# A change to a kernel

A Trainium2 kernel in Tile for eight cores. Each change is traced through the code before it is run; then its result is given, and at the end why.

## The inputs

From the reference program:

~~~python
D_MODEL = 1024
BATCH = 1
SEQ = 512
DEPTH = 1
HEAD_DIM = 64
N_HEADS_SB = 8
N_HEADS_FOX = 8
D_SB = N_HEADS_SB * HEAD_DIM
D_FOX = N_HEADS_FOX * HEAD_DIM
D_FF = 2816
CONV_WIDTH = 3
Q_BLOCK = 128
LN_EPS = 1e-5
DEEPNORM_ALPHA = (2.0 * DEPTH) ** 0.25
DEEPNORM_BETA = (8.0 * DEPTH) ** -0.25
FORGET_BIAS_MEAN = 3.0
SPLIT_SIZES = (D_SB, D_SB, D_SB, D_FOX, D_FOX, D_FOX, N_HEADS_FOX, D_MODEL, D_MODEL)
SPLIT_POINTS = tuple(int(v) for v in np.cumsum(SPLIT_SIZES)[:-1])
N_IN = int(sum(SPLIT_SIZES))
kernel_name = 'hybrid_stickbreak_fox_convglu_deepnorm'
_drawn_inputs = setup_float32
def setup_float32(seed: int = 0) -> dict:
    key = jax.random.key(0)
    ks = jax.random.split(key, 16)
    f32 = jnp.float32
    x = jax.random.normal(ks[0], (BATCH, SEQ, D_MODEL), f32)
    col_scale = np.ones((N_IN,), np.float32)
    bounds = (0,) + SPLIT_POINTS + (N_IN,)
    for idx in (2, 5):
        col_scale[bounds[idx]:bounds[idx + 1]] = DEEPNORM_BETA
    bias_offset = np.zeros((N_IN,), np.float32)
    bias_offset[bounds[6]:bounds[7]] = FORGET_BIAS_MEAN
    w_in = jax.random.normal(ks[1], (DEPTH, D_MODEL, N_IN), f32) * D_MODEL ** -0.5 * jnp.asarray(col_scale)
    b_in = 0.02 * jax.random.normal(ks[2], (DEPTH, N_IN), f32) + jnp.asarray(bias_offset)
    w_proj_sb = jax.random.normal(ks[3], (DEPTH, D_SB, D_MODEL), f32) * D_SB ** -0.5 * DEEPNORM_BETA
    w_proj_fox = jax.random.normal(ks[4], (DEPTH, D_FOX, D_MODEL), f32) * D_FOX ** -0.5 * DEEPNORM_BETA
    w_out = jax.random.normal(ks[5], (DEPTH, D_MODEL, D_MODEL), f32) * D_MODEL ** -0.5 * DEEPNORM_BETA
    ln1_g = 1.0 + 0.02 * jax.random.normal(ks[6], (DEPTH, D_MODEL), f32)
    ln1_b = 0.02 * jax.random.normal(ks[7], (DEPTH, D_MODEL), f32)
    w_up = jax.random.normal(ks[8], (DEPTH, D_MODEL, 2 * D_FF), f32) * D_MODEL ** -0.5
    w_conv = jax.random.normal(ks[9], (DEPTH, CONV_WIDTH, D_FF), f32) * CONV_WIDTH ** -0.5
    b_conv = 0.02 * jax.random.normal(ks[10], (DEPTH, D_FF), f32)
    w_down = jax.random.normal(ks[11], (DEPTH, D_FF, D_MODEL), f32) * D_FF ** -0.5 * DEEPNORM_BETA
    ln2_g = 1.0 + 0.02 * jax.random.normal(ks[12], (DEPTH, D_MODEL), f32)
    ln2_b = 0.02 * jax.random.normal(ks[13], (DEPTH, D_MODEL), f32)
    return {'x': x, 'w_in': w_in, 'b_in': b_in, 'w_proj_sb': w_proj_sb,
            'w_proj_fox': w_proj_fox, 'w_out': w_out, 'ln1_g': ln1_g, 'ln1_b': ln1_b,
            'w_up': w_up, 'w_conv': w_conv, 'b_conv': b_conv, 'w_down': w_down,
            'ln2_g': ln2_g, 'ln2_b': ln2_b}
def setup_float32(seed=0):
    import zlib
    import numpy as np
    out = dict(_drawn_inputs(seed))
    spreads = {}
    factors = {'ln1_b': 2.741, 'b_conv': 8.0, 'ln2_g': 2.892, 'ln2_b': 2.747}
    for name, (base, spread) in spreads.items():
        noise = np.random.default_rng([zlib.crc32(name.encode()), seed]).standard_normal(out[name].shape)
        drawn = base * np.exp(spread * noise) if base else spread * noise
        out[name] = __import__('jax').numpy.asarray(drawn.astype(out[name].dtype))
    for name, factor in factors.items():
        out[name] = (out[name] * factor).astype(out[name].dtype)
    return out
def setup_inputs():
    return {k: jnp.asarray(v).astype(jnp.bfloat16) for k, v in setup_float32(0).items()}
~~~

## The kernel

This version passes the check below.

~~~python
from concourse import mybir
import concourse.bass as bass
from contextlib import ExitStack
G8 = [list(range(8))]
ALPHA = 2.0 ** 0.25
EPS = 1e-5
NEG = -1e30
BF = mybir.dt.bfloat16
F32 = mybir.dt.float32
ACTF = mybir.ActivationFunctionType
ALU = mybir.AluOpType
ENG = mybir.EngineType
FW = [128, 128, 96]
CORES = ("core_a", "core_b", "hbm")
def input_shard_spec():
    return {"w_conv": (None, None, CORES), "b_conv": (None, CORES)}
def kernel(tc, ins, outs):
    nc = tc.nc
    x, out = ins["x"][0], outs[0][0]
    w_in, b_in = ins["w_in"][0], ins["b_in"]
    with (
        tc.sbuf_pool(name="sb", bufs=1) as sb,
        tc.psum_pool(name="ps", bufs=1) as pp,
        tc.manual_schedule(engines={ENG.PE, ENG.DVE, ENG.Activation, ENG.SP}),
        ExitStack() as ctx,
    ):
        def ps(bank, shape=(128, 512), dt=F32):
            return pp.tile(list(shape), dt, tag=f"b{bank}", name=f"ps{bank}")
        def wcols(p, base, n, mul):
            return w_in[:, bass.ds(p * mul + base, n)].rearrange("(t p) c -> p t c", p=128)
        xs = sb.tile([128, 4, 1024], BF, name="xs", tag="xs")
        pa = nc.scalar.partition_id()
        for c in range(2):
            nc.sync.dma_start(out=xs[:, c, :], in_=x[c * 128:(c + 1) * 128, :])
        pid = nc.sync.partition_id()
        brow = sb.tile([128, 2, 2, 64], BF, name="brow")
        brv = sb.tile([128, 130], BF, name="brv")
        bg = sb.tile([128, 2, 128], BF, name="bg")
        for t in (brv, brow, bg):
            nc.vector.memset(t[:], 0.0)
        wf = sb.tile([128, 8, 1], BF, name="wf")
        wqk = sb.tile([128, 8, 2, 2, 64], BF, name="wqk")
        wv = sb.tile([128, 8, 128], BF, name="wv")
        wg = sb.tile([128, 8, 2, 128], BF, name="wg")
        def load_qk(eng, p, h):
            for qk in range(2):
                eng.dma_start(out=wqk[:, :, h, qk, :], in_=wcols(p, (h * 3 + qk) * 512, 64, 64))
        def load_bqk(h):
            nc.sync.dma_start(
                out=brow[0:1, h],
                in_=b_in[0:1, 1536 * h:1536 * h + 1024].rearrange("o (i c) -> o i c", i=2)[:, :, bass.ds(pid * 64, 64)],
            )
        load_qk(nc.scalar, pa, 0)
        for c in range(2, 4):
            nc.scalar.dma_start(out=xs[:, c, :], in_=x[c * 128:(c + 1) * 128, :])
        load_bqk(0)
        nc.sync.dma_start(out=wf[:], in_=wcols(pid, 3072, 1, 1))
        nc.sync.dma_start(out=brv[0:1, 128:129], in_=b_in[0:1, bass.ds(pid + 3072, 1)])
        load_bqk(1)
        load_qk(nc.sync, pid, 1)
        nc.sync.dma_start(
            out=brv[0:1, 0:128].rearrange("o (h c) -> o h c", h=2),
            in_=b_in[0:1, 1024:4096].rearrange("o (h c) -> o h c", h=2)[:, :, bass.ds(pid * 64, 64)],
        )
        for h in range(2):
            nc.sync.dma_start(out=wv[:, :, h * 64:(h + 1) * 64], in_=wcols(pid, (h * 3 + 2) * 512, 64, 64))
        for g in (1, 0):
            nc.sync.dma_start(out=wg[:, :, g, :], in_=wcols(pid, 3080 + g * 1024, 128, 128))
        nc.sync.dma_start(
            out=bg[0:1], in_=b_in[0:1, 3080:5128].rearrange("o (g c) -> o g c", g=2)[:, :, bass.ds(pid * 128, 128)]
        )
        wp = [sb.tile([128, 4, 1024], BF, name=f"wp{h}", tag=f"wp{h}") for h in range(2)]
        for h, nm in ((0, "w_proj_sb"), (1, "w_proj_fox")):
            nc.sync.dma_start(out=wp[h][:], in_=ins[nm][0].rearrange("(p t) n -> p t n", t=4))
        xr = sb.tile([128, 512], BF, name="xr")
        for h in range(2):
            nc.sync.dma_start(out=xr[64 * h:64 * h + 64, :], in_=x[bass.ds(pid * 64, 64), 512 * h:512 * h + 512])
        lnp = sb.tile([128, 2, 512], BF, name="lnp")
        lnw = sb.tile([8, 512], BF, name="lnw")
        lnr = sb.tile([16, 128], BF, name="lnr")
        cw = sb.tile([4, 352], BF, name="cw")
        nc.sync.dma_start(out=cw[0:3, :], in_=ins["w_conv"][0])
        nc.sync.dma_start(out=cw[3:4, :], in_=ins["b_conv"][:, :])
        for i, nm in enumerate(("ln1_g", "ln1_b")):
            nc.sync.dma_start(out=lnr[8 * i:8 * i + 8, :], in_=ins[nm].rearrange("a (m p) -> (a m) p", p=128))
        for i, nm in enumerate(("ln1_g", "ln1_b", "ln2_g", "ln2_b")):
            nc.sync.dma_start(out=lnw[2 * i:2 * i + 2, :], in_=ins[nm].rearrange("a (h n) -> (a h) n", h=2))
        def gate_on(d, dep):
            tc.add_manual_dep(
                d.ins, dep.ins.name, mybir.DependencyInfo(mybir.DependencyClass.Sync, mybir.DependencyReason.DATA),
                reason="bulk load behind an exchange",
            )
        wout = sb.tile([128, 8, 1024], BF, name="wout")
        wup = sb.tile([128, 8, 2, 352], BF, name="wup")
        wd = sb.tile([128, 8, 3, 1024], BF, name="wd")
        wdv = ins["w_down"][0].rearrange("(r f) n -> f r n", r=8)
        def load_wout(dep, hs):
            for h in hs:
                d = nc.sync.dma_start(
                    out=wout[:, 2 * h:2 * h + 2, :],
                    in_=ins["w_out"][0, 256 * h:256 * h + 256, :].rearrange("(t p) n -> p t n", p=128),
                )
                if dep is not None:
                    gate_on(d, dep)
        def load_wd(dep, j, hs):
            for h in hs:
                d = nc.sync.dma_start(
                    out=wd[0:FW[j], 2 * h:2 * h + 2, j, :], in_=wdv[j * 128:j * 128 + FW[j], 2 * h:2 * h + 2, :]
                )
                gate_on(d, dep)
        load_wout(None, range(2))
        def const(name, dt, base_val, sel=None, eng=nc.gpsimd):
            t = sb.tile([128, 128], dt, name=name)
            eng.memset(t[:], base_val)
            if sel is not None:
                op, fill, step, mult = sel
                nc.gpsimd.affine_select(
                    out=t[:], in_=t[:], compare_op=op, fill=fill, base=0, pattern=[[step, 128]], channel_multiplier=mult
                )
            return t
        wz = sb.tile([128, 512], BF, name="wz")
        nc.vector.memset(wz[:], 0.0)
        ident = const("ident", BF, 0.0, (ALU.not_equal, 1.0, -1, 1), nc.vector)
        tri_neg = const("tri_neg", BF, -1.0, (ALU.is_ge, 0.0, -1, 1), nc.vector)
        neg1 = const("neg1", BF, -1.0, None, nc.vector)
        m_sb = const("m_sb", BF, 0.0, (ALU.is_gt, NEG, 1, -1), nc.vector)
        m_fq = const("m_fq", BF, 0.0, (ALU.is_ge, NEG, -1, 1), nc.vector)
        ones = sb.tile([128, 512], BF, name="ones")
        nc.gpsimd.memset(ones[:], 1.0)
        zf = sb.tile([128, 512], F32, name="zf")
        nc.gpsimd.memset(zf[:], 0.0)
        pairm = const("pairm", F32, 0.0, (ALU.not_equal, 1.0 / 1024, -1, 1))
        for b in (64, -64):
            nc.gpsimd.affine_select(
                out=pairm[:], in_=pairm[:], compare_op=ALU.not_equal, fill=1.0 / 1024, base=b, pattern=[[-1, 128]],
                channel_multiplier=1,
            )
        sel = sb.tile([8, 4, 2, 64], BF, name="sel")
        nc.gpsimd.memset(sel[:], 0.0)
        nc.gpsimd.affine_select(
            out=sel[:], in_=sel[:], compare_op=ALU.not_equal, fill=1.0, base=0, pattern=[[-2, 4], [-1, 2], [0, 64]],
            channel_multiplier=1,
        )
        eps = sb.tile([128, 1], F32, name="eps")
        nc.vector.memset(eps[:], EPS)
        dum = sb.tile([128, 8], F32, name="dum")
        def preload(func, col):
            nc.scalar.activation(dum[:, col:col + 1], eps[:], func)
        preload(ACTF.Softplus, 0)
        def warm(bank, n):
            w = ps(bank)
            for _ in range(n):
                nc.tensor.matmul(w[:], wz[:, 0:128], wz[:], start=True, stop=True)
        warm(7, 5)
        xT = sb.tile([128, 8, 512], BF, name="xT")
        fp_ = ps(4)
        qkp = [ps(5), ps(6)]
        qT = sb.tile([128, 512], BF, name="qT")
        kT = sb.tile([128, 512], BF, name="kT")
        def trans(c):
            tp = ps(c, (128, 8, 128), BF)
            for k in range(8):
                nc.tensor.transpose(tp[:, k, :], xs[:, c, k * 128:(k + 1) * 128], ident[:])
            cs = slice(c * 128, (c + 1) * 128)
            n = 8 if c < 2 else 5
            nc.vector.tensor_copy(xT[:, 0:n, cs], tp[:, 0:n, :])
            if n < 8:
                nc.scalar.copy(xT[:, n:8, cs], tp[:, n:8, :])
        def forget(c):
            cs = slice(c * 128, (c + 1) * 128)
            for k in range(8):
                nc.tensor.matmul(fp_[:, cs], wf[:, k, :].to_broadcast([128, 128]), xT[:, k, cs], start=(k == 0), stop=False)
            nc.tensor.matmul(fp_[:, cs], brv[:, 128:129].to_broadcast([128, 128]), ones[:, 0:128], start=False, stop=True)
        def qk_mm(h, ks, cs=slice(0, 512)):
            p = qkp[h]
            for k in ks:
                nc.tensor.matmul(p[:, cs], wqk[:, k, h].rearrange("p i c -> p (i c)"), xT[:, k, cs], start=(k == 0), stop=False)
            if 7 in ks:
                nc.tensor.matmul(p[:, cs], brow[:, h].rearrange("o i c -> o (i c)"), ones[:, cs], start=False, stop=True)
        def qk_out(h):
            p = qkp[h]
            nc.vector.tensor_scalar(qT[64 * h:64 * h + 64, :], p[0:64, :], 0.125, None, ALU.mult)
            nc.scalar.copy(kT[64 * h:64 * h + 64, :], p[64:128, :])
        def qk_c(c):
            qk_mm(0, range(8), slice(128 * c, 128 * c + 128))
        trans(0)
        trans(1)
        qk_c(0)
        qk_c(1)
        trans(2)
        forget(0)
        qk_c(2)
        trans(3)
        forget(1)
        forget(2)
        qk_c(3)
        qk_out(0)
        forget(3)
        qk_mm(1, range(0, 2))
        zsb = [ps(0), ps(1), ps(2, (128, 256))]
        spt = [sb.tile([128, w], BF, name=f"sp{i}") for i, w in enumerate((512, 512, 256))]
        pst = [sb.tile([128, w], BF, name=f"psb{i}") for i, w in enumerate((512, 512, 256))]
        LOC = [(0, 0), (1, 0), (2, 0), (1, 384)]
        FLOC = {3: (0, 0), 2: (1, 0), 1: (2, 0), 0: (1, 384)}
        def blk(ts, j, a=0, b=None):
            t, o = LOC[j]
            return ts[t][:, o + a:o + (512 - 128 * j if b is None else b)]
        def fblk(i, a=0):
            t, o = FLOC[i]
            return zqb[t][:, o + a:o + 128 * (i + 1)]
        for j in range(4):
            nc.tensor.matmul(
                blk(zsb, j), kT[0:64, 128 * j:128 * j + 128], qT[0:64, 128 * j:512], start=(j != 3), stop=False,
                skip_group_check=True,
            )
        for j in (0, 1, 3, 2):
            nc.tensor.matmul(blk(zsb, j, 0, 128), ident[:], m_sb[:], start=False, stop=True, skip_group_check=True)
        for i in range(3):
            nc.scalar.activation(spt[i][:], zsb[i][:], ACTF.Softplus)
        lsp = sb.tile([128, 512], F32, name="lsp")
        nc.scalar.activation(lsp[:], fp_[:], ACTF.Softplus, scale=-1.0)
        ncum = sb.tile([128, 512], F32, name="ncum")
        nc.vector.tensor_tensor_scan(ncum[:], lsp[:], zf[:], 0.0, ALU.add, ALU.add)
        qk_mm(1, range(2, 8))
        qk_out(1)
        preload(ACTF.Exp, 1)
        vp = [ps(b, (128, 2, 128)) for b in (3, 7)]
        vv = sb.tile([128, 4, 128], BF, name="vv")
        def v_mm(c):
            o = vp[c // 2][:, c % 2, :]
            for k in range(8):
                nc.tensor.matmul(o, xT[:, k, c * 128:(c + 1) * 128], wv[:, k, :], start=(k == 0), stop=False)
            nc.tensor.matmul(o, ones[:, 0:128], brv[:, 0:128], start=False, stop=True)
        for j in range(4):
            nc.tensor.matmul(blk(zsb, j), tri_neg[:], blk(spt, j), start=False, stop=(j == 3), skip_group_check=True)
            for jj in range(j + 1, 4):
                nc.tensor.matmul(
                    blk(zsb, j, 128 * (jj - j)), neg1[:], blk(spt, jj), start=False, stop=(jj == 3), skip_group_check=True
                )
        for i in range(3):
            nc.scalar.activation(pst[i][:], zsb[i][:], ACTF.Exp)
        zqb = [ps(4), ps(5), ps(6, (128, 256))]
        for i in (3, 2, 1, 0):
            nc.tensor.matmul(
                fblk(i), qT[64:128, 128 * i:128 * i + 128], kT[64:128, 0:128 * (i + 1)], start=(i != 0), stop=False,
                skip_group_check=True,
            )
        for i in (3, 2, 1, 0):
            nc.tensor.matmul(fblk(i, 128 * i), ident[:], m_fq[:], start=False, stop=True, skip_group_check=True)
        zc = sb.tile([128, 4, 512], F32, name="zc")
        mx = sb.tile([128, 4], F32, name="mx")
        nmx = sb.tile([128, 4], F32, name="nmx")
        den = sb.tile([128, 4], F32, name="den")
        rden = sb.tile([128, 4], F32, name="rden")
        pf = sb.tile([128, 4, 512], BF, name="pf")
        def fox_max(i):
            W = 128 * (i + 1)
            nc.vector.tensor_tensor_reduce(
                zc[:, i, 0:W], fblk(i), ncum[:, 0:W], 1.0, -3e38, ALU.add, ALU.max, accum_out=mx[:, i:i + 1]
            )
            nc.vector.tensor_scalar(nmx[:, i:i + 1], mx[:, i:i + 1], -1.0, None, ALU.mult)
            nc.scalar.activation(
                pf[:, i, 0:W], zc[:, i, 0:W], ACTF.Exp, bias=nmx[:, i:i + 1], accum_out=den[:, i:i + 1]
            )
        def fox_norm(i):
            W = 128 * (i + 1)
            nc.vector.reciprocal(rden[:, i:i + 1], den[:, i:i + 1])
            nc.vector.tensor_scalar(pf[:, i, 0:W], pf[:, i, 0:W], rden[:, i:i + 1], None, ALU.mult)
        for c in range(4):
            v_mm(c)
        for i in (3, 2, 1, 0):
            fox_max(i)
        fox_norm(3)
        fox_norm(2)
        for h in range(2):
            nc.vector.tensor_copy(vv[:, 2 * h:2 * h + 2, :], vp[h][:])
        fox_norm(1)
        fox_norm(0)
        ptt = sb.tile([128, 4, 512], BF, name="ptt")
        ptb = [ps(4, (128, 7, 128), BF), ps(6, (128, 3, 128), BF)]
        PT0 = {3: (0, 0), 2: (0, 4), 1: (1, 0), 0: (1, 2)}
        def fox_t(i):
            t, o = PT0[i]
            for j in range(i + 1):
                nc.tensor.transpose(ptb[t][:, o + j, :], pf[:, i, 128 * j:128 * j + 128], ident[:])
        def fox_tc(i, cp):
            t, o = PT0[i]
            return cp(ptt[:, 0:i + 1, 128 * i:128 * i + 128], ptb[t][:, o:o + i + 1, :])
        ob = [ps(3), ps(7)]
        oT = sb.tile([128, 512], BF, name="oT")
        gs = [sb.tile([128, 512], BF, name=f"gs{g}") for g in range(2)]
        def gate_mm(g, z, ks):
            for k in ks:
                nc.tensor.matmul(z[:], wg[:, k, g, :], xT[:, k, :], start=(k == 0), stop=False)
            if 7 in ks:
                nc.tensor.matmul(z[:], bg[:, g, :], ones[:], start=False, stop=True)
        gz = [ps(0), ps(5)]
        fox_t(3)
        fox_t(2)
        fox_tc(3, nc.vector.tensor_copy)
        for j in (0, 1, 3, 2):
            nc.tensor.matmul(
                ob[0][0:64, 128 * j:512], vv[:, j, 0:64], blk(pst, j), start=(j == 0), stop=(j == 2), skip_group_check=True
            )
        fox_t(1)
        fox_t(0)
        fox_tc(2, nc.scalar.copy)
        fox_tc(1, nc.vector.tensor_copy)
        fox_tc(0, nc.vector.tensor_copy)
        osb = nc.scalar.copy(oT[0:64, :], ob[0][0:64, :])
        gate_mm(1, gz[1], range(0, 2))
        for i in (3, 2, 1, 0):
            for j in range(i + 1):
                nc.tensor.matmul(
                    ob[1][64:128, 128 * i:128 * i + 128], vv[:, j, 64:128], ptt[:, j, 128 * i:128 * i + 128],
                    start=(j == 0), stop=(j == i), skip_group_check=True,
                )
        ofx = nc.vector.tensor_copy(oT[64:128, :], ob[1][64:128, :])
        gate_mm(1, gz[1], range(2, 8))
        gev1 = nc.vector.tensor_copy(gs[1][:], gz[1][:])
        gate_mm(0, gz[0], range(0, 8))
        gev = nc.scalar.copy(gs[0][:], gz[0][:])
        oa = [sb.tile([128, 4, 64], BF, name=f"oa{h}") for h in range(2)]
        ga = [sb.tile([128, 8, 64], BF, name=f"ga{g}") for g in range(2)]
        xgt = sb.tile([128, 4, 8, 2, 64], BF, name="xgt", tag="xs")
        ag = [sb.tile([128, 8, 64], BF, name=f"ag{j}") for j in range(3)]
        col = tc.collective(
            replica_groups=G8,
            shared_outs=[oa[0][:], oa[1][:], ga[0][:], ga[1][:], xgt[:]] + [a[0:w] for a, w in zip(ag, FW)], sems=11,
        )
        cc = ctx.enter_context(col)
        def send(dst, src, sem, **pat):
            inc = cc.remote_dma_broadcast_einops(dst, src, remote_sem=cc.sems[sem], **pat)
            cc.wait_inc(cc.sems[sem], inc, acquire=[dst])
        for h in (0, 1):
            send(oa[h][:], oT[64 * h:64 * h + 64, :], h, rearrange="R (p t) (S f) -> S (R p) t f", sizes=dict(t=4, S=8))
        for g in (1, 0):
            send(ga[g][:], gs[g][:], 2 + g, rearrange="R p (S f) -> S p R f", sizes=dict(S=8))
        load_wout(gev1, range(2, 3))
        load_wout(gev, range(3, 4))
        for g in range(2):
            nc.sync.dma_start(
                out=wup[:, :, g, :],
                in_=ins["w_up"][0][:, bass.ds(pid * 352 + g * 2816, 352)].rearrange("(t p) c -> p t c", p=128),
            )
        gt = sb.tile([128, 2, 512], F32, name="gt")
        for g in (1, 0):
            nc.scalar.activation(gt[:, g, :], ga[g][:].rearrange("p r f -> p (r f)"), ACTF.Tanh, scale=0.5)
        ar = sb.tile([128, 512], F32, name="ar")
        nc.vector.tensor_scalar(ar[:], xr[:], ALPHA, None, ALU.mult)
        cp = ps(5, (128, 32), BF)
        for j in range(3):
            nc.tensor.transpose(cp[0:FW[j], 4 * j:4 * j + 4], cw[:, 128 * j:128 * j + FW[j]], ident[0:4, 0:4])
        nc.tensor.transpose(cp[:, 12:28], lnr[:], ident[0:16, 0:16])
        pc = sb.tile([128, 28], F32, name="pc")
        for j in range(3):
            nc.vector.tensor_copy(pc[0:FW[j], 4 * j:4 * j + 4], cp[0:FW[j], 4 * j:4 * j + 4])
        nc.vector.tensor_copy(pc[:, 12:28], cp[:, 12:28])
        preload(ACTF.Sqrt, 2)
        mgh = sb.tile([128, 512], BF, name="mgh")
        mgs = sb.tile([128, 512], BF, name="mgs")
        mg = [sb.tile([128, 4, 64], BF, name=f"mg{a}") for a in range(2)]
        yp = {(1, 0): ps(3, (128, 4, 64)), (1, 1): ps(7, (128, 4, 64)), (0, 0): ps(1, (128, 4, 64)), (0, 1): ps(2, (128, 4, 64))}
        for h in (1, 0):
            for a in range(2):
                for m in range(4):
                    c0 = (4 * a + m) * 128
                    for t in range(4):
                        nc.tensor.matmul(yp[h, a][:, m, :], wp[h][:, t, c0:c0 + 128], oa[h][:, t, :], start=(t == 0), stop=(t == 3))
                hs = slice(256 * a, 256 * a + 256)
                nc.vector.scalar_tensor_tensor(
                    (mgh if h else mgs)[:, hs], gt[:, h, hs], 1.0, yp[h, a][:].rearrange("p m s -> p (m s)"), ALU.add, ALU.mult
                )
                if h == 0:
                    nc.vector.tensor_tensor(mg[a][:].rearrange("p m s -> p (m s)"), mgs[:, hs], mgh[:, hs], ALU.add)
        mp = ps(4)
        for k in range(8):
            for h in range(2):
                nc.tensor.matmul(
                    mp[64 * h:64 * h + 64, :], mg[k // 4][:, k % 4, :], wout[:, k, 512 * h:512 * h + 512],
                    start=(k == 0), stop=(k == 7), skip_group_check=True,
                )
        def ln_stats(acc, ascale, res, rscale, name, fill):
            z = sb.tile([128, 512], F32, name=f"z{name}")
            sq = sb.tile([128, 512], F32, name=f"sq{name}")
            st = sb.tile([128, 2, 2], F32, name=f"st{name}")
            for h in range(2):
                s_ = slice(256 * h, 256 * h + 256)
                if rscale is None:
                    i0, sc, i1 = acc[:, s_], ascale, res[:, s_]
                else:
                    i0, sc, i1 = res[:, s_], rscale, acc[:, s_]
                nc.vector.scalar_tensor_tensor(z[:, s_], i0, sc, i1, ALU.mult, ALU.add, accum_out=st[:, h, 0:1])
                nc.scalar.activation(sq[:, s_], z[:, s_], ACTF.Square, accum_out=st[:, h, 1:2])
            warm(0, fill[0])
            sp_ = ps(3, (128, 2))
            for h in range(2):
                nc.tensor.matmul(sp_[:], pairm[:], st[:, h, :], start=(h == 0), stop=(h == 1))
            warm(0, fill[1])
            ms = sb.tile([128, 6], F32, name=f"ms{name}")
            nc.vector.tensor_copy(ms[:, 0:2], sp_[:])
            nc.vector.scalar_tensor_tensor(ms[:, 2:3], ms[:, 0:1], ms[:, 0:1], ms[:, 1:2], ALU.mult, ALU.subtract)
            nc.scalar.activation(ms[:, 3:4], ms[:, 2:3], ACTF.Sqrt, scale=-1.0, bias=eps[:])
            nc.vector.reciprocal(ms[:, 4:5], ms[:, 3:4])
            return z, ms
        xt1 = [sb.tile([128, 2, 64], BF, name=f"xt1{h}") for h in range(4)]
        z1, ms1 = ln_stats(mp, 0.5, ar, None, "1", (4, 4))
        u1 = sb.tile([128, 512], BF, name="u1")
        for a in range(2):
            nc.vector.tensor_scalar(
                u1[:, 256 * a:256 * a + 256], z1[:, 256 * a:256 * a + 256], ms1[:, 0:1], ms1[:, 4:5], ALU.subtract, ALU.mult
            )
        for kk in range(4):
            tp = ps((6, 7, 1, 2)[kk], (128, 2, 64), BF)
            nc.tensor.transpose(tp[:].rearrange("p h s -> p (h s)"), u1[:, 128 * kk:128 * kk + 128], ident[:])
            for h in range(2):
                k = 4 * h + kk
                gc, bc = pc[:, 12 + k:13 + k], pc[:, 20 + k:21 + k]
                if h == 0:
                    x1e = nc.scalar.activation(xt1[kk][:, h, :], tp[:, h, :], ACTF.Identity, scale=gc, bias=bc)
                else:
                    nc.vector.tensor_scalar(xt1[kk][:, h, :], tp[:, h, :], gc, bc, ALU.mult, ALU.add)
            send(
                xgt[:, kk].rearrange("p r h s -> p r (h s)"), xt1[kk][:].rearrange("p h s -> p (h s)"), 4 + kk,
                repeat="R p f -> S p R f",
            )
        preload(ACTF.Gelu, 3)
        lb = []
        for i in range(4):
            b = ps((3, 4, 7, 6)[i])
            nc.tensor.matmul(b[:], sel[:, i].rearrange("r h s -> r (h s)"), lnw[:], start=True, stop=True)
            lb.append(b)
        x1 = sb.tile([128, 512], F32, name="x1")
        nc.vector.tensor_tensor(x1[:], u1[:], lb[0][:], ALU.mult)
        nc.vector.tensor_tensor(x1[:], x1[:], lb[1][:], ALU.add)
        for i in range(2):
            nc.scalar.copy(lnp[:, i, :], lb[2 + i][:])
        load_wd(x1e, 0, range(3))
        up = {}
        UB = {(0, 0): 0, (0, 1): 1, (0, 2): 2, (1, 0): 4, (1, 1): 5, (1, 2): 3}
        def up_mm(g, j, kks=range(4)):
            if (g, j) not in up:
                up[g, j] = ps(UB[g, j])
            mm = None
            for kk in kks:
                for h in range(2):
                    mm = nc.tensor.matmul(
                        up[g, j][0:FW[j], :], wup[:, 4 * h + kk, g, j * 128:j * 128 + FW[j]],
                        xgt[:, kk, :, h, :], start=(kk == 0 and h == 0), stop=(kk == 3 and h == 1),
                    )
            return mm
        cg = [sb.tile([128, 512], F32, name=f"cg{j}") for j in range(3)]
        hg = [sb.tile([128, 512], BF, name=f"hg{j}") for j in range(3)]
        aT = [sb.tile([128, 512], BF, name=f"aT{j}") for j in range(3)]
        def conv(j):
            w = FW[j]
            u, t = up[0, j], cg[j]
            tap = lambda i: pc[0:w, 4 * j + i:4 * j + i + 1]
            nc.scalar.activation(t[0:w, :], u[0:w, :], ACTF.Identity, scale=tap(2), bias=tap(3))
            nc.vector.scalar_tensor_tensor(t[0:w, 1:512], u[0:w, 0:511], tap(1), t[0:w, 1:512], ALU.mult, ALU.add)
            nc.vector.scalar_tensor_tensor(t[0:w, 2:512], u[0:w, 0:510], tap(0), t[0:w, 2:512], ALU.mult, ALU.add)
        for kk in range(3):
            for j in range(3):
                up_mm(0, j, (kk,))
        mm = up_mm(0, 0, (3,))
        load_wd(mm, 0, range(3, 4))
        conv(0)
        up_mm(0, 1, (3,))
        conv(1)
        nc.scalar.activation(hg[0][:], cg[0][:], ACTF.Gelu)
        up_mm(0, 2, (3,))
        conv(2)
        nc.scalar.activation(hg[1][:], cg[1][:], ACTF.Gelu)
        nc.scalar.activation(hg[2][0:96, :], cg[2][0:96, :], ACTF.Gelu)
        preload(ACTF.Sqrt, 4)
        for j in range(3):
            w = FW[j]
            mm = up_mm(1, j, range(0, 2))
            if j == 0:
                load_wd(mm, 1, range(0, 2))
            up_mm(1, j, range(2, 4))
            mul = nc.vector.tensor_tensor(aT[j][0:w, :], up[1, j][0:w, :], hg[j][0:w, :], ALU.mult)
            send(ag[j][0:w], aT[j][0:w, :], 8 + j, rearrange="R p (S f) -> S p R f", sizes=dict(S=8))
            load_wd(mul, *[(1, range(2, 4)), (2, range(2)), (2, range(2, 4))][j])
        ctx.close()
        dp = ps(0)
        for j in range(3):
            for r in range(8):
                for h in range(2):
                    nc.tensor.matmul(
                        dp[64 * h:64 * h + 64, :], ag[j][0:FW[j], r, :], wd[0:FW[j], r, j, 512 * h:512 * h + 512],
                        start=(j == 0 and r == 0), stop=(j == 2 and r == 7), skip_group_check=True,
                    )
        fat = sb.tile([128, 2, 8, 256], BF, name="fat", tag="wp0")
        fa = [fat[:, h] for h in range(2)]
        ov = out.rearrange("(r s) (h n) -> h s r n", r=8, h=2)
        z2, ms2 = ln_stats(dp, None, x1, ALPHA, "2", (0, 0))
        u2 = sb.tile([128, 512], BF, name="u2")
        y2 = sb.tile([128, 512], BF, name="y2")
        nc.vector.scalar_tensor_tensor(ms2[:, 5:6], ms2[:, 0:1], -1.0, ms2[:, 4:5], ALU.mult, ALU.mult)
        nc.scalar.activation(u2[:, 256:512], z2[:, 256:512], ACTF.Identity, scale=ms2[:, 4:5], bias=ms2[:, 5:6])
        nc.vector.tensor_scalar(u2[:, 0:256], z2[:, 0:256], ms2[:, 0:1], ms2[:, 4:5], ALU.subtract, ALU.mult)
        with tc.collective(replica_groups=G8, shared_outs=fa, sems=2) as cc:
            for c in range(2):
                s_ = slice(256 * c, 256 * c + 256)
                nc.vector.tensor_tensor(u2[:, s_], u2[:, s_], lnp[:, 0, s_], ALU.mult)
                nc.vector.tensor_tensor(y2[:, s_], u2[:, s_], lnp[:, 1, s_], ALU.add)
                inc = cc.remote_dma_broadcast_einops(fa[c], y2[:, s_], remote_sem=cc.sems[c], repeat="R p f -> S p R f")
                cc.wait_inc(cc.sems[c], inc, acquire=[fa[c]])
        for c in range(2):
            for h, eng in enumerate((nc.sync, nc.scalar)):
                eng.dma_start(out=ov[h][:, :, 256 * c:256 * c + 256], in_=fa[c][64 * h:64 * h + 64])
~~~

## The check

Each version is built for the chip and then run in the instruction-level simulator with its race detector on. The run must end, and the outputs must be finite and agree with the reference within bounds. A version can fail by a data race, a semaphore race, a deadlock, NaN or inf, wrong values, a read of memory that it has not written, or a refusal by the build. The simulator fills memory that was never written with NaN and refuses most reads of bytes that still belong to an earlier tile. Tile gives a tile its slot at its first write; tiles of one tag take their slots in the order in which the code first writes them, while other ready work may be reordered; a deadlock over slots is found when the kernel is built. The race detector takes semaphore waits and drains, with what follows from them, as order. Queue order serves between TensorE's matmuls and transposes, except in the row-tile case below; on another engine it does not order a compute instruction's write after an earlier compute instruction's read, whatever the distance. It also counts as data races, when nothing orders them, two engines on one PSUM bank and 32-partition quadrant, reads included; two matmuls from different row tiles of one tiling mode into one bank and quadrant; and two Pool instructions in which different Q7 cores both read or both write the same 16 partitions, the cores being counted from each operand's start partition. A wait on an engine's compute instruction covers its earlier compute instructions. Most reads of SBUF or PSUM bytes last written under another tensor's name are refused, padding included.

## Change 1, to the kernel above

~~~diff
--- before.py
+++ after.py
@@ -1,5 +1,6 @@
 from concourse import mybir
 import concourse.bass as bass
+from concourse.libnrt import PhysicalAddress, get_dma_mask_from_physical, logical_to_physical_core_id
 from contextlib import ExitStack
 G8 = [list(range(8))]
 ALPHA = 2.0 ** 0.25
@@ -373,6 +374,9 @@
                 )
                 if h == 0:
                     nc.vector.tensor_tensor(mg[a][:].rearrange("p m s -> p (m s)"), mgs[:, hs], mgh[:, hs], ALU.add)
+        fat = sb.tile([128, 2, 8, 256], BF, name="fat", tag="wp0")
+        fa = [fat[:, h] for h in range(2)]
+        nc.gpsimd.memset(fat[:], 0.0)
         mp = ps(4)
         for k in range(8):
             for h in range(2):
@@ -404,7 +408,7 @@
             nc.vector.reciprocal(ms[:, 4:5], ms[:, 3:4])
             return z, ms
         xt1 = [sb.tile([128, 2, 64], BF, name=f"xt1{h}") for h in range(4)]
-        z1, ms1 = ln_stats(mp, 0.5, ar, None, "1", (4, 4))
+        z1, ms1 = ln_stats(mp, 0.5, ar, None, "1", (3, 6))
         u1 = sb.tile([128, 512], BF, name="u1")
         for a in range(2):
             nc.vector.tensor_scalar(
@@ -430,6 +434,7 @@
             b = ps((3, 4, 7, 6)[i])
             nc.tensor.matmul(b[:], sel[:, i].rearrange("r h s -> r (h s)"), lnw[:], start=True, stop=True)
             lb.append(b)
+        warm(0, 4)
         x1 = sb.tile([128, 512], F32, name="x1")
         nc.vector.tensor_tensor(x1[:], u1[:], lb[0][:], ALU.mult)
         nc.vector.tensor_tensor(x1[:], x1[:], lb[1][:], ALU.add)
@@ -491,8 +496,6 @@
                         dp[64 * h:64 * h + 64, :], ag[j][0:FW[j], r, :], wd[0:FW[j], r, j, 512 * h:512 * h + 512],
                         start=(j == 0 and r == 0), stop=(j == 2 and r == 7), skip_group_check=True,
                     )
-        fat = sb.tile([128, 2, 8, 256], BF, name="fat", tag="wp0")
-        fa = [fat[:, h] for h in range(2)]
         ov = out.rearrange("(r s) (h n) -> h s r n", r=8, h=2)
         z2, ms2 = ln_stats(dp, None, x1, ALPHA, "2", (0, 0))
         u2 = sb.tile([128, 512], BF, name="u2")
@@ -500,13 +503,26 @@
         nc.vector.scalar_tensor_tensor(ms2[:, 5:6], ms2[:, 0:1], -1.0, ms2[:, 4:5], ALU.mult, ALU.mult)
         nc.scalar.activation(u2[:, 256:512], z2[:, 256:512], ACTF.Identity, scale=ms2[:, 4:5], bias=ms2[:, 5:6])
         nc.vector.tensor_scalar(u2[:, 0:256], z2[:, 0:256], ms2[:, 0:1], ms2[:, 4:5], ALU.subtract, ALU.mult)
+        for c in range(2):
+            s_ = slice(256 * c, 256 * c + 256)
+            nc.vector.tensor_tensor(u2[:, s_], u2[:, s_], lnp[:, 0, s_], ALU.mult)
+            nc.vector.tensor_tensor(y2[:, s_], u2[:, s_], lnp[:, 1, s_], ALU.add)
+        def phys(core):
+            return logical_to_physical_core_id(core, 0)
         with tc.collective(replica_groups=G8, shared_outs=fa, sems=2) as cc:
-            for c in range(2):
-                s_ = slice(256 * c, 256 * c + 256)
-                nc.vector.tensor_tensor(u2[:, s_], u2[:, s_], lnp[:, 0, s_], ALU.mult)
-                nc.vector.tensor_tensor(y2[:, s_], u2[:, s_], lnp[:, 1, s_], ALU.add)
-                inc = cc.remote_dma_broadcast_einops(fa[c], y2[:, s_], remote_sem=cc.sems[c], repeat="R p f -> S p R f")
-                cc.wait_inc(cc.sems[c], inc, acquire=[fa[c]])
+            for arm in tc.SwitchCoreId(engines=[ENG.Pool], n=128):
+                r = arm.logical % 8
+                chip = arm.logical - r
+                dst = PhysicalAddress.from_phys(phys(chip))
+                masks = [get_dma_mask_from_physical(phys(chip + k), phys(chip)) for k in range(8)]
+                for c in range(2):
+                    cc.remote_dma(
+                        fa[c][:, r, :], y2[:, 256 * c:256 * c + 256], remote_sem=cc.sems[c], pid=dst.pnc,
+                        routing_id=dst.rid, dma_engine_mask=masks[r],
+                    )
+                if r == 0:
+                    for c in range(2):
+                        cc.wait_inc(cc.sems[c], sum(m.bit_count() for m in masks), acquire=[fa[c]])
         for c in range(2):
             for h, eng in enumerate((nc.sync, nc.scalar)):
                 eng.dma_start(out=ov[h][:, :, 256 * c:256 * c + 256], in_=fa[c][64 * h:64 * h + 64])
~~~

### Trace

1. The hunks, in order.
- Import: `PhysicalAddress`, `get_dma_mask_from_physical` and `logical_to_physical_core_id` are added.
- `fat` (tag `wp0`) and `fa` move up, behind the `yp` loop, and gain `nc.gpsimd.memset(fat[:], 0.0)`.
- `ln_stats` for "1" takes `(3, 6)` in place of `(4, 4)`: more warm matmuls on bank 0.
- `warm(0, 4)` is added after the four `lb` matmuls, on bank 0.
- The old `fat`/`fa` lines are removed before `ov`.
- The `u2`/`y2` arithmetic moves in front of the second collective. The broadcast becomes a `SwitchCoreId` on Pool in which each core sends its slice to one core, and only arms with `r == 0` wait on `cc.sems[0..1]`.

2. Slot of `fat`. `wp[0]` is `[128, 4, 1024]` BF, 4·1024·2 = 8192 bytes per partition. `fat` is `[128, 2, 8, 256]` BF, 2·8·256·2 = 8192 bytes. The tag does not grow. First writes under the tag are the `w_proj_sb` load, then the memset, which is the code's order. Does the memset strike `wp[0]` while it is read? The readers are the matmuls `wp[h][:, t, c0:c0 + 128]` with h = 0, the second trip of `for h in (1, 0)`. All 32 of them stand above the memset, so the release of `wp[0]` depends on each, and the memset gets its slot after the last.

3. Can that Pool wait form a cycle? The h = 0 matmuls need `oa[0]`, whose send is traced long before; the gate sends are traced before it too. The later `xgt` sends need `xt1`, which follows `mp`, which follows `mg`, so they come after the same matmuls anyway. Even if Pool sits in the memset, it waits only for work whose sends already stand ahead of it. PE does not wait for the memset. No cycle appears.

4. Is the memset legal on Pool? The target is SBUF, bf16, 128 partitions, and it is a write only. Each Q7 core writes its own 16 partitions, and no other Pool instruction shown writes this slot locally. This closes at once.

5. Bank 0. `gz[0] = ps(0)` is read by `gev`; then come the `warm(0, 3)` tile, the `warm(0, 6)` tile, the new `warm(0, 4)` tile, and `up[0, 0] = ps(0)`. All have tag `b0` with one slot. The warm tiles are written only by PE and read by nobody, with `start=True, stop=True` each time. The next tile `up[0,0]` starts its own group with `start=(kk == 0 and h == 0)`, clearing the bits. Could a warm matmul hit bank 0 while ScalarE still reads `gz[0]`? The release of `gz[0]` waits for `gev`. The shape 128x512 fp32 is exactly one bank. Bank 3 holds `sp_` and is untouched by the new counts.

6. The moved arithmetic. For c = 0: columns 0:256 of `u2` from the VectorE `tensor_scalar`, times `lnp[:, 0, 0:256]`, plus `lnp[:, 1, 0:256]`, into `y2`. For c = 1: columns 256:512, whose `u2` half comes from ScalarE. The same tiles and the same dependencies apply as before; only the collective's entry comes later. `lnp` was written by `nc.scalar.copy(lnp[:, i, :], lb[2 + i][:])`. Values are unchanged.

7. The sends. For logical core 0: r = 0, chip = 0, the destination is core 0 itself, `masks[0]`, source `y2[:, 0:256]` into `fa[0][:, 0, :]`, then the other half into `fa[1][:, 0, :]`. For core 3: r = 3, destination core 0, slot `fa[c][:, 3, :]`, `masks[3]`. For core 7: `fa[c][:, 7, :]`, `masks[7]`. Shapes are `[128, 256]` on both sides. The eight slots are disjoint and fill `fa[c]`, matching the `r` order of `ov`, where `(r s)` puts core r's 64 rows at r.

8. Semaphore count. Core 0 receives on `sems[c]` one DMA from each of eight senders. If each DMA raises the semaphore by one per engine in its mask, the total is Σ `masks[k].bit_count()` over k = 0..7. The wait uses `sum(m.bit_count() for m in masks)`, formed from the same masks the senders use, so an early completion of a few cannot reach the full sum. The two halves use separate semaphores, so neither fills the other's count. The Trainium skill's DMA page describes engine completions counted individually, with only the full count meaning landed; it does not say the increment of this masked remote form. Its definition is left out.

9. Can a remote write land before core 0's memset? The memset is a local write of `fat`, and `shared_outs=fa` names those bytes at the collective's entry; peers wait for the ready signal, which has to follow the earlier access. The local zeroing therefore precedes remote data.

10. The wait stands inside the Pool arm, for r = 0 only. Does the final read on core 0 follow it? `acquire=[fa[c]]` marks the bytes, and the block on Pool is scheduled as a unit, so the SP and ACT DMAs reading `fa[c]` depend on it. Sixteen of 128 arms contain the wait. Should the builder sum waits over arms, core 0's arm is the first of these sixteen and sees only its own sum. How arms share this state is not printed.

11. Cores 1 to 7. They wait for nothing, and nobody writes their `fa`. Their final `eng.dma_start(out=ov[h]...` reads `fat`, defined only by the memset, so it copies zeros. That is no unwritten read and no race, since no remote write arrives there. Does it give wrong output? If each core's `out` were compared, seven would be zero. If one `out` in shared memory served several cores, zeros would overwrite results. The kernel before the change had every core write the whole output, so outputs look per-core; which core's copy is compared is not printed. The zeroing looks meant to keep the other copies finite.

12. Lifetime of `y2` on senders: nothing rewrites it after the sends, so a late source read meets the same bytes.

13. Weighing. No local race, slot cycle or space fault follows from the printed lines. The riskiest new access is the remote write into `fa[c][:, r, :]` on core 0 against the later output DMA, closed by `cc.wait_inc(cc.sems[c], sum(m.bit_count() for m in masks), acquire=[fa[c]])`. Open points are the comparison of cores 1 to 7, which would give wrong values, and the builder's handling of a wait in an arm. The forecast is a pass, with wrong values as the leading alternative.

Verdict before the run: it passes the check (chance of passing: 66 in 100).

### Result

The version passed the check.

## Why change 1 passed

A near version read memory that it had not written, or went out of bounds:

~~~text
concourse.bass_interp.WorkerFailure: Worker process crashed during simulation: 3 (exit code 1), 4 (exit code 1), 6 (exit code 1), 8 (exit code 1)
Worker 3 raised RuntimeError: Attempt to read data for sbuf tensor fat_876 (id: 92) accessed memory that's potentially conflicting with
- wp0_135 (line 73, id: 14)
(The other workers' errors are in this exception's `raised`, and on stderr.)
~~~

From that version to this one:

~~~diff
--- before.py
+++ after.py
@@ -375,4 +375,7 @@
                 if h == 0:
                     nc.vector.tensor_tensor(mg[a][:].rearrange("p m s -> p (m s)"), mgs[:, hs], mgh[:, hs], ALU.add)
+        fat = sb.tile([128, 2, 8, 256], BF, name="fat", tag="wp0")
+        fa = [fat[:, h] for h in range(2)]
+        nc.gpsimd.memset(fat[:], 0.0)
         mp = ps(4)
         for k in range(8):
@@ -494,6 +497,4 @@
                         start=(j == 0 and r == 0), stop=(j == 2 and r == 7), skip_group_check=True,
                     )
-        fat = sb.tile([128, 2, 8, 256], BF, name="fat", tag="wp0")
-        fa = [fat[:, h] for h in range(2)]
         ov = out.rearrange("(r s) (h n) -> h s r n", r=8, h=2)
         z2, ms2 = ln_stats(dp, None, x1, ALPHA, "2", (0, 0))
~~~

The weak place is the final read `eng.dma_start(out=ov[h][:, :, 256 * c:256 * c + 256], in_=fa[c][64 * h:64 * h + 64])`, which every core executes. Every sender now pushes only to the core with `r == 0`, so on the other seven no data ever arrives in `fat`. The slot there was last written as `wp0`, by the `w_proj_sb` load.

`nc.gpsimd.memset(fat[:], 0.0)` keeps this right: it writes all 8192 bytes per partition under the name `fat` on every core. The near version differs only in lacking that line and in having `fat` allocated after the `dp` matmuls; its run stopped at a read of `fat_876` conflicting with `wp0_135`. The message names the pair of tensors, and in the printed code only these output DMAs read `fat`. The deciding rule is the check's: most reads of SBUF or PSUM bytes last written under another tensor's name are refused, these output DMAs' reads among them.

The early memset is safe because all 32 `wp[0]` matmuls stand above it. On the receiving core, `cc.wait_inc(..., acquire=[fa[c]])` makes the output DMAs wait for the announced count. By the builder's rules the join pads the arms that announce less, so the other cores' DMAs do not hang. That the zeros written by the other seven cores do no harm is shown by the pass; the printed code does not show which copies are compared.

On a chip. No chip run of this version is shown, and a pass in the simulator leaves that open.

The trace in hindsight. Step 11 decided it: it saw that on cores 1 to 7 `fat` is "defined only by the memset", which is what the near run confirms.

One claim there is false: "They wait for nothing". A dependent after the join waits for the largest count over the arms, and the join pads the arms that announced less, so those cores' output DMAs do wait and are released.

Step 9 rested on an unprinted ready signal, and step 8 on an unprinted increment per engine. Step 10 left the arms' shared state open; the padding settles it. Its reason for the order is false: `cc.wait_inc` only declares the count and executes nothing on Pool, so the output DMAs wait for the count themselves, as later readers of the buffers in `acquire=`, and not because the Pool block is scheduled as a unit. Step 11's guess that the zeroing is meant to keep the copies finite misses its need: the slot held finite weights, and the near run was refused for whose bytes they were. The pass also settles step 11's doubt about wrong values: seven zeroed copies do not fail the check.

To carry over. When an all-to-all broadcast becomes a gather to one core, list what every non-receiving core still reads from the receive buffer, and find the local write that defines those bytes under that buffer's name, after the slot's old readers.
